# A change to a kernel

A Trainium2 kernel in raw Bass. Each change is traced through the code before it is run; then its result is given, and at the end why.

## The inputs

From the reference program:

~~~python
D_MODEL = 2048
BATCH = 1
SEQ = 256
DEPTH = 1
GRID_W = 64
CTX_LEN = 256
RWKV_HEADS = 16
RWKV_HEAD_DIM = 64
RWKV_WIDTH = RWKV_HEADS * RWKV_HEAD_DIM
DECAY_LORA = 96
ICL_LORA = 96
GATE_LORA = 64
RWKV_GN_EPS = 64e-5
GLA_HEADS = 4
GLA_KEY_DIM = 128
GLA_VAL_DIM = 256
GLA_QK_WIDTH = GLA_HEADS * GLA_KEY_DIM
GLA_V_WIDTH = GLA_HEADS * GLA_VAL_DIM
GLA_GATE_LORA = 16
GLA_TAU = 16.0
GLA_CHUNK = 64
GLA_NORM_EPS = 1e-5
D_FF_RAW = -(-8 * D_MODEL // 3)
D_FF = -(-D_FF_RAW // 256) * 256
NORM_EPS = 1e-6
RWKV_SPLITS = (RWKV_WIDTH, RWKV_WIDTH, RWKV_WIDTH, DECAY_LORA, DECAY_LORA, ICL_LORA, ICL_LORA, GATE_LORA)
GLA_SPLITS = (GLA_QK_WIDTH, GLA_QK_WIDTH, GLA_V_WIDTH, GLA_V_WIDTH, GLA_GATE_LORA, GLA_GATE_LORA)
RWKV_IN = sum(RWKV_SPLITS)
MIX_IN = RWKV_IN + sum(GLA_SPLITS)
N_IN = MIX_IN + 2 * D_MODEL
kernel_name = 'hybrid_rwkv7_gla_gated_dit_block'
~~~

The reference program's inputs, by name, type and shape:

~~~text
x: float32 [1, 256, 2048]
c: float32 [1, 2048]
ctx: float32 [1, 256, 2048]
c_ctx: float32 [2048]
ada_w: float32 [1, 2048, 12288]
ada_b: float32 [1, 12288]
norm_pre_mix: float32 [1, 2048]
norm_post_mix: float32 [1, 2048]
norm_pre_ffn: float32 [1, 2048]
norm_post_ffn: float32 [1, 2048]
w_in: float32 [1, 2048, 10720]
shift_mu: float32 [1, 3520]
rwkv_w0: float32 [1, 2, 1024]
rwkv_w2: float32 [1, 2, 96, 1024]
rwkv_a0: float32 [1, 2, 1024]
rwkv_a2: float32 [1, 2, 96, 1024]
rwkv_g2: float32 [1, 64, 1024]
rwkv_k_k: float32 [1, 1024]
rwkv_k_a: float32 [1, 1024]
rwkv_r_k: float32 [1, 16, 64]
rwkv_ln_g: float32 [1, 1024]
rwkv_ln_b: float32 [1, 1024]
w_rwkv_up: float32 [1, 1024, 2048]
gla_alpha_up: float32 [1, 2, 16, 512]
gla_alpha_b: float32 [1, 2, 512]
gla_norm_g: float32 [1, 1024]
w_gla_up: float32 [1, 1024, 2048]
w_out: float32 [1, 2048, 2048]
ffn_w_gate: float32 [1, 2048, 5632]
ffn_w_up: float32 [1, 2048, 5632]
ffn_w_down: float32 [1, 5632, 2048]
~~~

## The kernel

This version passes the check below. Parts that the changes do not touch are left out, as marked.

~~~python
import math
from contextlib import ExitStack
import concourse.bass as bass
from concourse import mybir
D = 2048
SEQ = 256
CTX = 256
GRID_W = 64
GRID_H = SEQ // GRID_W
RH, RD = 16, 64
RW = RH * RD
LORA = 96
GLORA = 64
GH, GK, GV = 4, 128, 256
GQW, GVW = GH * GK, GH * GV
GLR = 16
FF = 5632
P = 128
KT = D // P
TOK = CTX + SEQ
RWKV_IN = 3 * RW + 4 * LORA + GLORA
MIX_IN = RWKV_IN + 2 * GQW + 2 * GVW + 2 * GLR
PAIRS = RW // P
C = 64
NCH = TOK // C
NORM_EPS = 1e-6
# ... lines 27 to 47 left out
N_PX = 86
LORA_COLS = [3 * RW + LORA * n for n in range(5)]
LORA_TILES = [[(3 * RW + P * n, P)] for n in range(3)]
LORA_TILES += [[(3 * RW + 3 * P, RWKV_IN - 3 * RW - 3 * P), (RWKV_IN + 2 * GQW + 2 * GVW, 2 * GLR)]]
LORA_WIDE = [sum(w for _, w in tile) for tile in LORA_TILES]
def lora_rows(px, at, n):
    return px.rearrange("f p t -> (f p) t")[T_LORA * P + at:T_LORA * P + at + n, :]
RAW = 4
TILE = 2048
KH = 8
LATE = 2 * KT
LATE_N = 6 * KT - LATE
LATE_CW = 2048
LATE_FOLDS = LATE_N * P // LATE_CW
def b32(ap):
    return ap.bitcast(f32)
def hybrid_block(nc, A, out):
# ... lines 65 to 68 left out
    def sem(name):
        live.append(nc.alloc_semaphore(name=name))
        return live[-1]
# ... lines 72 to 86 left out
    px = dram("px_scratch", (N_PX, P, TOK))
# ... lines 88 to 93 left out
    def alloc(stack, name, shape, dt=f32):
        return stack.enter_context(nc.sbuf_tensor(name, shape, dt))
    def psum(stack, name, cols):
        cols = -(-cols // 512) * 512
        return stack.enter_context(nc.psum_tensor(name, [P, cols], f32))
    with top:
        ident = alloc(top, "ident", [P, P])
        ones = alloc(top, "ones", [P, P])
        head_ones = alloc(top, "head_ones", [P, P])
        prm = alloc(top, "prm", [P, PROWS * P])
        modv = alloc(top, "modv", [P, 6 * KT, 2])
# ... lines 105 to 108 left out
        def col(name, n=0, w=1):
            return prm[:, COL[name] + n:COL[name] + n + w]
        class Raw:
            def __init__(self, tag, slots):
                self.slots = slots
                self.landed = [nc.alloc_semaphore(name=f"{tag}_w_landed{n}") for n in range(RAW)]
# ... lines 115 to 134 left out
            def load(self, eng, src, m, t, shape):
                s = m % self.R
                if self.prefetched and isinstance(t, int) and t < self.R:
                    return
                if not (isinstance(t, int) and t < self.R):
                    lo = self.lo_odd if m % 2 else self.lo_even
                    eng.wait_ge(lo, halves(t, 1 - self.R // 2))
                w = shape[0] * shape[1]
                eng.dma_start(self.raw[:, s, 0:w].rearrange("p (k n) -> p k n", k=shape[0]), src)\
                   .then_inc(self.landed[s], 16)
            def load_beside(self, eng, sources, m, t):
                s, wide = m % self.R, sum(n for _, n in sources)
                eng.wait_ge(self.lo_odd if m % 2 else self.lo_even, halves(t, 1 - self.R // 2))
                at = 0
                for src, n in sources:
                    eng.dma_start(self.raw[:, s, 0:KT * wide].rearrange("p (k n) -> p k n", k=KT)[:, :, at:at + n], src)\
                       .then_inc(self.landed[s], 16)
                    at += n
# ... lines 153 to 157 left out
            def split_hi(self, act, m, t, w=TILE, extra=0):
                s = m % self.R
                act.wait_ge(self.landed[s], landings(t, self.landed_before + 16 * extra))
                if not (isinstance(t, int) and t < self.S):
                    act.wait_ge(self.used, t - self.S + 1)
                act.activation(self.hi[:, m % self.S, 0:w], self.raw[:, s, 0:w], ACT.Copy)\
                   .then_inc(self.hi_done, 1)
            def split_lo(self, eng, m, t, w=TILE):
                s = m % self.R
                eng.wait_ge(self.hi_done, t + 1)
                eng.tensor_tensor(self.lo[:, m % self.S, 0:w], self.raw[:, s, 0:w],
                                  b32(self.hi[:, m % self.S, 0:w]), ALU.subtract)\
                   .then_inc(self.lo_odd if m % 2 else self.lo_even, 1)
            def wait_split(self, pe, m, t):
                pe.wait_ge(self.lo_odd if m % 2 else self.lo_even, halves(t, 1))
        class Tile:
            def __init__(self, i, per, const):
                self.i, self.per, self.const = i, per, const
# ... lines 176 to 196 left out
        def mm3(pe, o, wh, wl, xh, xl, first, last):
            pe.matmul(o, wh, xh, start=first, stop=False)
            pe.matmul(o, wh, xl, start=False, stop=False)
            return pe.matmul(o, wl, xh, start=False, stop=last)
        def mm_wide(pe, o, wh, wl, x, k, first, last):
            both, hi = o.rearrange("p (a t) -> p a t", a=2), o[:, 0:SEQ]
# ... lines 203 to 207 left out
        ph_hx, ph_h = ExitStack(), ExitStack()
        tail_at = -(-nc.sbuf_base // 32) * 32
        with ph_hx:
# ... lines 211 to 220 stand in the diff
                raw.close()
                end_phase()
# ... lines 223 to 229 left out
def phase_inputs(nc, A, env):
    alloc, psum, sem, col = (env[k] for k in ("alloc", "psum", "sem", "col"))
    ident, ones, head_ones, prm, modv = (env[k] for k in ("ident", "ones", "head_ones", "prm", "modv"))
    h_hi, h_lo = env["h_hi"], env["h_lo"]
    one_minus_mu, half_mu, one_minus_ka = env["one_minus_mu"], env["half_mu"], env["one_minus_ka"]
    raw, siluc = env["raw"], env["siluc"]
# ... lines 236 to 251 left out
        q, at = COL[name], 0
# ... lines 253 to 256 left out
    s_const = sem("i_constants_made")
    s_prow = sem("i_param_rows_landed")
    s_prmT = sem("i_params_transposed")
    s_prm = sem("i_params_ready")
# ... lines 261 to 272 stand in the diff
    s_rowc = sem("i_ada_row_copied")
# ... lines 274 to 277 left out
    s_hh = sem("i_h_hi_ready")
    s_hl, s_hlo = sem("i_h_lo_even_ready"), sem("i_h_lo_odd_ready")
    ada = A["ada_w"].rearrange("a (k p) n -> p (a k) n", p=P)
    CW = 512
    PANELS = LATE * P // CW
    TILES = 4 * PANELS
    def panel(p):
        return p // 2 + PANELS // 2 * (p % 2)
    with ExitStack() as st:
        prow = alloc(st, "prow", [P, PROWS, P])
        xt = alloc(st, "xt", [P, 2, D])
        fm = alloc(st, "fm", [P, KT, TOK])
# ... lines 290 to 305 stand in the diff
            eng.tensor_tensor(h_lo[:, k, :], hbuf[:, k % 2, :], b32(h_hi[:, k, :]), ALU.subtract)\
               .then_inc(done_sem, 1)
        tokens = [(xt[:, 0], A["ctx"][0, 0:P, :]), (xt[:, 1], A["ctx"][0, P:2 * P, :]),
                  (x_rows[:, 0], A["x"][0, 0:P, :]), (x_rows[:, 1], A["x"][0, P:2 * P, :])]
        with nc.Block() as block:
# ... lines 311 to 333 left out
            def _(sp):
                for n, (to, src) in enumerate(tokens):
                    sp.dma_start(to, src).then_inc(s_xt[n], 16)
                for t in range(TILES):
                    if t >= RAW:
                        sp.wait_ge(s_used, t - RAW + 1)
# ... lines 340 to 345 stand in the diff
                    sp.dma_start(raw.slots[:, n].rearrange("p (k n) -> p k n", k=shape[0]), src)\
                      .then_inc(raw.landed[n], 16)
# ... lines 348 to 368 stand in the diff
                    for f in range(4):
# ... lines 370 to 381 stand in the diff
                for t in range(TILES):
                    p, q = t // 4, t % 4
                    pe.wait_ge(raw.landed[t % RAW], 16 * (t // RAW + 1))
                    for g in range(4):
# ... lines 386 to 430 stand in the diff
                dve.tensor_tensor(siluc[:].rearrange("p v k -> p (v k)"), c, sigc[:], ALU.mult)
# ... lines 432 to 438 stand in the diff
                dve.tensor_scalar(half_mu[:], mu, 0.5, None, ALU.mult)
                dve.tensor_scalar(one_minus_ka[:], col("rwkv_k_a", 0, PAIRS), -1.0, 1.0, ALU.mult, ALU.add)
                def row(p):
                    dve.wait_ge(s_used, 4 * p + 4)
                    if p >= 2:
                        dve.wait_ge(s_modp, p - 1)
                    dve.tensor_copy(rows[:, p % 2, :], p_row[p % 2][:]).then_inc(s_rowc, 1)
                def mod(p):
                    at = 4 * panel(p)
                    dve.wait_ge(s_modp, p + 1)
# ... lines 449 to 458 stand in the diff
                    dve.scalar_tensor_tensor(out=gain[:, at, :], in0=modv[:, KT + 4 * j:KT + 4 * j + 4, :], scalar=1.0,
# ... lines 460 to 466 stand in the diff
                        for v, lo in ((1, 0), (0, CTX)):
                            last = dve.tensor_scalar(hbuf[:, k % 2, lo:lo + CTX], fm[:, k, lo:lo + CTX],
                                                     gain[:, k, v:v + 1], modv[:, k, v:v + 1], ALU.mult, ALU.add)
# ... lines 470 to 488 stand in the diff
                    mod(2 * j + 1)
                    group(j)
# ... lines 491 to 497 left out
def phase_w_in(nc, A, env):
    alloc, psum, sem, Ring = (env[k] for k in ("alloc", "psum", "sem", "Ring"))
    h_hi, h_lo, px = env["h_hi"], env["h_lo"], env["px"]
# ... lines 501 to 517 stand in the diff
            for seg in W_IN_SEGMENTS:
                n = seg[1] // 2
# ... lines 520 to 523 left out
        def start(i, before):
            return isinstance(i, int) and i + before == 0
# ... lines 526 to 535 left out
        with nc.Block() as block:
            @block.sync
            def _(sp):
                def body(seg, i, before, prev):
                    for m in range(4):
# ... lines 541 to 544 left out
                        elif m < 3 and prev:
                            late.load(sp, prev[0], prev[1], 2 * m + 2, 2 * m + 4)
# ... lines 547 to 564 stand in the diff
                                  .rearrange("f p t -> p f t"), stage[:, g, :, toks(seg)]).then_inc(s_out[g], 16)
                def body(seg, i, before, prev):
                    for m in range(4):
                        ring.split_hi(act, m, tile_no(i, 4, m + 4 * before))
                        if m == 1 and not (isinstance(i, int) and i == 0):
# ... lines 570 to 583 stand in the diff
            def _(pool):
                def body(seg, i, before, prev):
# ... lines 586 to 603 stand in the diff
                            dve.wait_ge(s_evac, i * 2 + (2 * b + g))
                        dve.tensor_copy(low[:], both[:, :, SEQ:]).then_inc(s_low, 1)
                        dve.wait_ge(s_low, i * 2 + (2 * (wide_before(before) - back) + g + 1))
                        dve.tensor_tensor(stage[:, g, :, CTX:], both[:, :, 0:SEQ], low[:], ALU.add).then_inc(s_evac, 1)
                    else:
                        dve.tensor_copy(stage[:, g], both).then_inc(s_evac, 1)
                def body(seg, i, before, prev):
                    ring.split_lo(dve, 0, tile_no(i, 4, 4 * before))
                    if not (isinstance(i, int) and i == 0):
                        copy(seg, i, before, 1, 1)
# ... lines 614 to 648 stand in the diff
                def body(seg, i, before, prev):
                    ts = slice(0, TOK)
                    for g in range(2):
                        if not start(i, before):
                            pe.wait_ge(s_evac, i * 2 + (2 * before + g - 1))
                        for q in range(2):
                            m = 2 * g + q
                            ring.wait_split(pe, m, tile_no(i, 4, m + 4 * before))
                            s = m % ring.S
                            for f in range(2):
                                o = pp[g][:, f * TOK:(f + 1) * TOK]
                                for k in range(KH):
                                    at = slice(k * 256 + f * P, k * 256 + (f + 1) * P)
                                    kk = KH * q + k
                                    if seg[2]:
                                        last = mm_wide(pe, o, ring.hi[:, s, at], ring.lo[:, s, at], h_x, kk, kk == 0,
                                                       kk == KT - 1)
                                        continue
# ... lines 667 to 689 stand in the diff
        alloc, sem = env["alloc"], env["sem"]
        self.w = A["ada_w"].rearrange("a (k p) n -> p (a k) n", p=P)
        self.c, self.acc = env["siluc"], env["late_acc"]
        self.raw = env["hx"][:].rearrange("p (a k) t -> p a (k t)", a=2)
        self.landed = [sem(f"late_ada_landed{n}") for n in range(2)]
        self.used = sem("late_ada_used")
        self.base, n = {}, 0
        for key, seg in enumerate(W_IN_SEGMENTS):
            self.base[key] = n
            n += len(LATE_STEPS[key]) * (seg[1] // 2)
    def steps(self, seg, i, lo, hi, back=0):
# ... lines 701 to 709 left out
    def load(self, eng, seg, i, lo, hi, back=0):
        for i, c, t, kk, cg in self.steps(seg, i, lo, hi, back):
            if not (isinstance(i, int) and t < 2):
                eng.wait_ge(self.used, i * c + (t - 1))
            at = LATE * P + cg * LATE_CW
            eng.dma_start(self.raw[:, t % 2], self.w[:, bass.ds(kk, 1), at:at + LATE_CW]
                          .rearrange("p k n -> p (k n)")).then_inc(self.landed[t % 2], 16)
    def accumulate(self, dve, seg, i, lo, hi):
        for i, c, t, kk, cg in self.steps(seg, i, lo, hi):
# ... lines 719 to 731 left out
    def __init__(self, stack, env, A):
        nc, alloc = env["nc"], env["alloc"]
        self.w = A["w_in"].rearrange("a (k p) n -> p (a k) n", p=P)
        self.hx, self.px, self.live = env["hx"], env["px"], env["live"]
        self.raw = alloc(stack, "gate_w", [P, 2, TILE])
        self.stage = alloc(stack, "gate_stage", [P, self.STAGES, SEQ])
        self.landed = [nc.alloc_semaphore(name=f"gate_w_landed{n}") for n in range(2)]
        self.used = nc.alloc_semaphore(name="gate_w_used")
        self.copied = nc.alloc_semaphore(name="gate_copied")
        self.stored = [nc.alloc_semaphore(name=f"gate_stored{n}") for n in range(self.STAGES)]
    def begin(self, first, tiles, banks):
        self.first, self.tiles, self.banks = first, tiles, banks
# ... lines 744 to 746 left out
    def load(self, eng, t):
        t += self.first
        if t >= 2:
            eng.wait_ge(self.used, t - 1)
        at = MIX_IN + P * t
        eng.dma_start(self.raw[:, t % 2].rearrange("p (k n) -> p k n", k=KT), self.w[:, :, at:at + P])\
           .then_inc(self.landed[t % 2], 16)
# ... lines 754 to 766 left out
        at = self.first + t
# ... lines 768 to 773 left out
        at = self.first + t
# ... lines 775 to 781 left out
    alloc, psum, sem, col, px = (env[k] for k in ("alloc", "psum", "sem", "col", "px"))
# ... lines 783 to 795 left out
    s_kx, s_sq, s_ss, s_mx, s_nrm = (sem(f"r_{n}") for n in
                                     ("k_scaled", "k_squared", "k_square_sums", "norm_floored", "norm_ready"))
# ... lines 798 to 836 left out
        gates = env["gates"].begin(GLA_GATES, 2 * KT - GLA_GATES - Gates.SCAN,
                      [psum(st, f"r_pg{n}", 512) for n in range(2)])
# ... lines 839 to 851 left out
                def load(j):
                    if j >= 2:
                        sp.wait_ge(s_mk, j - 1)
                        sp.wait_ge(s_nk, j - 1)
                        sp.wait_ge(s_nr, j - 1)
                    for n, t in enumerate((T_K, T_V)):
                        sp.dma_start(pad[:, j % 2, n, :, 1:SEQ + 1], px[t + j].rearrange("p (s t) -> p s t", s=2))\
                          .then_inc(s_in[j % 2], 16)
                    sp.dma_start(rpad[:, j % 2, 1:SEQ + 1], px[T_R + j, :, CTX:]).then_inc(s_in[j % 2], 16)
# ... lines 861 to 1069 left out
    alloc, psum, sem = (env[k] for k in ("alloc", "psum", "sem"))
# ... lines 1071 to 1099 left out
        xt = pair_of("xt", [U8, C])
# ... lines 1101 to 1105 left out
        S = pair_of("S", [U8, C])
# ... lines 1107 to 1112 left out
        gates = env["gates"].begin(2 * KT - Gates.SCAN, Gates.SCAN, [pb[1][:, 0:BANK]])
# ... lines 1114 to 1246 left out
                def turn(c, d, l, src):
                    dve.transpose(turned[d][:], src).then_inc(sm("turned", d), 1)
                    dve.wait_ge(sm("turned", d), c * GROW + (l + 1))
                    dve.tensor_tensor(quads(step[d][:]), quads(turned[d][:]), mask(LEVEL + l, d), ALU.mult)\
                       .then_inc(sm("step", d), 1)
# ... lines 1252 to 1595 left out
def phase_gla(nc, A, out, env):
    alloc, psum, sem, col, px = (env[k] for k in ("alloc", "psum", "sem", "col", "px"))
    ident, ones, yb_d = (env[k] for k in ("ident", "ones", "yb_d"))
    BT = SEQ // P
    LEVELS = 8
    VT = GVW // P
    ORDER = [(l, d) for l in range(LEVELS) for d in range(2)]
    (s_w, s_lx, s_q, s_k, s_v, s_g, s_zero, s_z, s_zc, s_abs, s_exp, s_ln, s_la, s_b, s_qp, s_kp, s_vp, s_vt, s_vtc,
     s_be, s_bx, s_kc, s_kt, s_ktc, s_S, s_Sc, s_qb, s_qbm, s_diff, s_e, s_Q, s_K, s_att, s_sel, s_sel2, s_o, s_oc,
     s_osq, s_oss, s_std, s_sqrt, s_rec, s_sig, s_silu, s_yb1, s_yb, s_st, s_v2, s_mask) = \
# ... lines 1606 to 1617 left out
    with ExitStack() as st:
# ... lines 1619 to 1632 left out
        B = [alloc(st, f"B{d}", [P, GH, TOK]) for d in range(2)]
# ... lines 1634 to 1639 stand in the diff
        K = alloc(st, "K", [P, 2, GH, SEQ])
# ... lines 1641 to 1644 left out
        pl = [psum(st, f"pl{n}", 512) for n in range(4)]
        po = [psum(st, f"po{n}", 512) for n in range(4)]
        s_lp, s_lc = sem("g_late_sums"), sem("g_late_modulation_ready")
# ... lines 1648 to 1653 stand in the diff
                sp.wait_ge(s_zero, 1)
                for d in range(2):
                    sp.dma_start(up[GLR * d:GLR * d + GLR, d, :], A["gla_alpha_up"][0, d]).then_inc(s_w, 16)
# ... lines 1657 to 1665 stand in the diff
                sp.dma_start(gr[:], rows(T_GG, VT, CTX)).then_inc(s_g, 16)
                for t in range(2, GLA_GATES):
# ... lines 1668 to 1763 left out
            def _(dve):
# ... lines 1765 to 1770 left out
                dve.tensor_reduce(fold[:], ident[:].rearrange("p (b j) -> p j b", j=32).unsqueeze(1)
                                  .broadcast_to([P, 4, 32, 4]), mybir.AxisListType.X, ALU.add).then_inc(s_fold, 1)
# ... lines 1773 to 1783 stand in the diff
                                             in0=zb[d][:].rearrange("p h t -> p (h t)"), scalar=0.0,
# ... lines 1785 to 1844 left out
                dve.reciprocal(rec, rec).then_inc(s_rec, 1)
# ... lines 1846 to 1852 left out
                for f in range(VT):
                    dve.wait_ge(s_yb1, f + 1)
# ... lines 1855 to 1867 stand in the diff
                    if n >= 4:
# ... lines 1869 to 1875 stand in the diff
                    if n < 4:
# ... lines 1877 to 1943 left out
                for h in range(GH):
                    pe.wait_ge(s_osq, h + 1)
                    for f in range(2):
# ... lines 1947 to 1953 stand in the diff
    return p[:].rearrange("p (f a t) -> p f a t", f=2, a=2)[:, :, part]
# ... lines 1955 to 1964 left out
    psum, sem, Ring, col, ident, ones = (env[k] for k in ("psum", "sem", "Ring", "col", "ident", "ones"))
    tile_no, bodies, mm_wide, modv, px = (env[k] for k in ("tile_no", "bodies", "mm_wide", "modv", "px"))
    post_d, head_ones, row_d = (env[k] for k in ("post_d", "head_ones", "row_d"))
    s_pin, s_mean, s_cen, s_sq, s_var, s_ve, s_sqrt, s_rec, s_spread, s_gn, s_aff, s_b, s_y, s_pick = \
# ... lines 1969 to 1974 left out
    s_gcol, s_gcst, s_row, s_x, s_o, s_osq, s_og, s_ms_sum, s_ms, s_std, s_r, s_x1, s_x1sq, s_diag, s_T, s_hb, s_hhi, s_hlo = (sem(f"o_{n}") for n in (
            "gain_columns", "gain_rows_stored", "gain_row_landed", "x_landed", "out_ready", "out_squared", "out_gained",
            "squares_added", "mean_squares", "std", "rstd", "x1_ready", "x1_squared", "diagonals", "h_transposed", "h_ready", "h_hi",
            "h_lo"))
# ... lines 1979 to 1992 left out
    sq = place("b_sq", 80, [P, PAIRS, SEQ])
    post = place("b_post", 88, [P, 2 * PAIRS, SEQ])
    gated = place("m_gated", 104, [P, KT, SEQ])
    low = place("m_low", 120, [P, 2, SEQ])
    gate = place("m_gate", 122, [P, 2, 2, SEQ])
    work = place("m_work", 126, [P, 2, 2, SEQ])
    row = place("o_gain_row", 64, [P, D])
# ... lines 2000 to 2005 left out
    stage = place("f_stage", 130, [P, 2, SEQ])
    x = place("o_x", 132, [P, 2, D])
    hb = place("o_h", 148, [P, 2, 2, SEQ])
    junk = place("o_junk", 152, [P, 512])
    junk_x = place("o_junk_x", 82, [P, 512])
    diag = place("o_diag", 154, [P, 2, P])
# ... lines 2012 to 2016 left out
    stat = place("o_stat", 81, [P, 4, 5])
# ... lines 2018 to 2026 left out
        ring = Ring(st, "m", raw, 0, parts=(slots, m_lo_ring))
# ... lines 2028 to 2493 left out
                def turn(p, b):
                    if p >= 4:
                        pe.wait_ge(s_hb, 2 * p - 6)
                    for f in range(2):
                        k = 2 * p + f
                        at = f * SEQ + b * P
                        last = pe.matmul(pT[p % 4][:, at:at + P], x[:, b, k * P:(k + 1) * P], diag[:, b, :],
                                         start=True, stop=True)
                    if b:
                        last.then_inc(s_T, 1)
# ... lines 2504 to 2574 left out
    alloc, end_phase = env["alloc"], env["end_phase"]
    tail_at, gates = env["tail_at"], env["gates"]
# ... lines 2577 to 2582 left out
        raw = env["Raw"]("t", place("t_w_raw", -32, [P, RAW, TILE]))
# ... lines 2584 to 2627 left out
def kernel(**inputs):
# ... lines 2629 to 2632 left out
    arrays, A = {}, {}
    for name in _INS:
        a = np.ascontiguousarray(inputs[name])
        arrays[f"in_{name}"] = a
        A[name] = nc.dram_tensor(f"in_{name}", a.shape, mybir.dt.from_np(a.dtype), kind="ExternalInput").ap()
    for name, a in consts().items():
        arrays[name] = a
        A[name] = nc.dram_tensor(name, a.shape, f32, kind="ExternalInput").ap()
# ... lines 2641 to 2644 left out
~~~

## The check

Each version is built for the chip and then run in the instruction-level simulator with its race detector on. The run must end, and the outputs must be finite and agree with the reference within bounds. A version can fail by a data race, a semaphore race, a deadlock, NaN or inf, wrong values, a read of memory that it has not written, or a refusal by the build. The simulator fills memory that was never written with NaN and refuses most reads of bytes that still belong to an earlier tile.

## Change 1, to the kernel above

~~~diff
--- before.py
+++ after.py
@@ -211,10 +211,12 @@
             hx = alloc(ph_hx, "h_of_x", [P, KT, SEQ])
             late_sum = alloc(ph_hx, "late_sum", [P, LATE_N * P // 32])
             with ph_h:
-                late_acc = alloc(ph_h, "late_acc", [P, LATE_N * P])
                 h_pair = alloc(ph_h, "h", [P, 2, KT, TOK], f32r)
                 h_hi, h_lo = h_pair[:, 0], h_pair[:, 1]
                 raw = Raw("h", alloc(ph_h, "h_w_raw", [P, RAW, TILE]))
+                late_at = nc.sbuf_base + 4 * (2 * RAW * TILE + 2 * SEQ)
+                late_acc = nc.alloc_sbuf_tensor_at("late_acc", [P, LATE_N * P], f32, offset=late_at)
+                early = EarlyLora(ph_h, locals(), A)
                 phase_inputs(nc, A, locals())
                 end_phase()
                 phase_w_in(nc, A, locals())
@@ -261,12 +263,14 @@
     s_xt = [sem(f"i_tokens_landed{n}") for n in range(4)]
     s_xT = sem("i_tokens_transposed")
     s_fm = sem("i_tokens_evacuated")
-    s_sq = sem("i_squares_ready")
-    s_ss = sem("i_square_sums_added")
-    s_ssall = sem("i_square_sums_ready")
+    s_sq = sem("i_squares_summed")
+    s_ms = sem("i_mean_squares_ready")
     s_std = sem("i_std_ready")
     s_rstd = sem("i_rstd_ready")
-    s_nrm = sem("i_normalised")
+    s_diag = sem("i_diagonals_ready")
+    s_ew = [sem(f"i_early_w_landed{n}") for n in range(2)]
+    s_ehi, s_elo, s_eused = sem("i_early_w_hi"), sem("i_early_w_lo"), sem("i_early_w_used")
+    early = env["early"]
     s_sig = sem("i_c_sigmoid")
     s_sc = sem("i_c_silu")
     s_used = sem("i_ada_tile_used")
@@ -290,16 +294,18 @@
         c_cols = alloc(st, "c_cols", [P, KT, 32])
         sigc = alloc(st, "sigc", [P, 2 * KT])
         sel = alloc(st, "sel", [P, 2])
-        sq = env["late_acc"][:].rearrange("p (k t) -> p k t", k=KT)
         x_rows = env["hx"][:].rearrange("p k t -> p (k t)").rearrange("p (n d) -> p n d", n=2)
-        rstd = alloc(st, "rstd", [P, TOK])
+        stat = alloc(st, "i_stat", [P, 2, 4])
+        diag = alloc(st, "i_diag", [P, 4, P])
         hbuf = alloc(st, "hbuf", [P, 2, TOK])
         rows = alloc(st, "ada_rows", [P, 2, CW])
         gain = alloc(st, "gain", [P, KT, 2])
         p_row = [psum(st, f"p_row{n}", CW) for n in range(2)]
         p_col = psum(st, "p_col", 512)
-        p_xT = [psum(st, f"p_xT{n}", TOK) for n in range(2)]
-        p_ss = psum(st, "p_ss", TOK)
+        p_xT = early.banks[2:4]
+        e_n = early.WIDE * KT // early.GROUPS
+        e_raw = [xt[:, n, 0:e_n] for n in range(2)]
+        junk = fm[:].rearrange("p k t -> p (k t)")
         def low(eng, k, done_sem):
             eng.wait_ge(s_h, k + 1)
             eng.wait_ge(s_hh, k + 1)
@@ -340,6 +346,13 @@
                     at = panel(t // 4) * CW
                     sp.dma_start(raw.slots[:, t % RAW].rearrange("p (k n) -> p k n", k=4),
                                  ada[:, 4 * (t % 4):4 * (t % 4) + 4, at:at + CW]).then_inc(raw.landed[t % RAW], 16)
+                    if t % 8 == 7:
+                        j = t // 8
+                        if j == 0:
+                            sp.wait_ge(s_xT, 16)
+                        if j >= 2:
+                            sp.wait_ge(s_elo, j - 1)
+                        early.load(sp, e_raw[j % 2], j, s_ew[j % 2])
                 sources, shape = first_w_in(A)
                 for n, src in enumerate(sources):
                     sp.wait_ge(s_used, TILES - RAW + 1 + n)
@@ -348,21 +361,25 @@
             @block.tensor
             def _(pe):
                 pe.wait_ge(s_const, 3)
-                def turn(n):
-                    pe.wait_ge(s_xt[n], 16)
-                    for g in range(4):
-                        b = 4 * n + g
-                        if b >= 2:
-                            pe.wait_ge(s_fm, b - 1)
-                        for f in range(4):
-                            last = pe.transpose(p_xT[b % 2][:, f * P:(f + 1) * P],
-                                                tokens[n][0][:, (4 * g + f) * P:(4 * g + f + 1) * P], ident[:])
-                        last.then_inc(s_xT, 1)
-                def square_sums(q):
-                    pe.wait_ge(s_sq, q + 1)
-                    for k in range(4 * q, 4 * q + 4):
-                        last = pe.matmul(p_ss[:], ones[:], sq[:, k, :], start=k == 0, stop=k == KT - 1)
-                    last.then_inc(s_ss, 1)
+                def turn(b):
+                    g, n = b // 4, b % 4
+                    if b >= 2:
+                        pe.wait_ge(s_fm, b - 1)
+                    for f in range(4):
+                        last = pe.matmul(p_xT[b % 2][:, f * P:(f + 1) * P],
+                                         tokens[n][0][:, (4 * g + f) * P:(4 * g + f + 1) * P], diag[:, n, :],
+                                         start=True, stop=True)
+                    last.then_inc(s_xT, 1)
+                def early_product(j, o):
+                    if o == 0:
+                        pe.wait_ge(s_elo, j + 1)
+                        pe.wait_ge(s_fm, 16)
+                        pe.wait_ge(s_hh, 4 * j + 4)
+                        pe.wait_ge(s_hl, 2 * j + 2)
+                        pe.wait_ge(s_hlo, 2 * j + 2)
+                    last = early.multiply(pe, j, o)
+                    if o == 3:
+                        last.then_inc(s_eused, 1)
                 def columns(p):
                     pe.wait_ge(s_rowc, p + 1)
                     pe.wait_ge(s_modc, p)
@@ -370,12 +387,13 @@
                         last = pe.matmul(p_col[:, 2 * f:2 * f + 2], rows[:, p % 2, f * P:(f + 1) * P], sel[:],
                                          start=True, stop=True)
                     last.then_inc(s_modp, 1)
-                turn(0)
                 pe.wait_ge(s_prow, 16 * len(pieces))
                 for r in range(PROWS):
                     last = pe.transpose(p_col[:, r * P:(r + 1) * P], prow[:, r, :], ident[:])
                 last.then_inc(s_prmT, 1)
-                turn(1)
+                pe.wait_ge(s_diag, 4)
+                for b in range(4):
+                    turn(b)
                 pe.wait_ge(s_const, 10)
                 pe.wait_ge(s_prm, 1)
                 pe.wait_ge(s_sc, 1)
@@ -386,45 +404,60 @@
                         last = pe.matmul(p_row[p % 2][32 * g:32 * g + 32, :], c_cols[:, 4 * q + g, :],
                                          raw.slots[:, t % RAW, g * CW:(g + 1) * CW], start=q == 0, stop=q == 3)
                     last.then_inc(s_used, 1)
-                    if t < 2:
-                        turn(2 + t)
-                    if 4 <= t < 8:
-                        square_sums(t - 4)
+                    if t < 6:
+                        turn(4 + 2 * t)
+                        turn(5 + 2 * t)
                     if q == 0 and p:
                         columns(p - 1)
+                    if t >= 12 and t % 8 >= 4 and t < TILES - 2:
+                        early_product(t // 8 - 1, t % 4)
                 columns(PANELS - 1)
+                for o in (2, 3):
+                    early_product(PANELS // 2 - 2, o)
             @block.scalar
             def _(act):
                 act.wait_ge(s_const, 1)
                 for tile, row, n, w, src in pieces:
                     act.dma_start(prow[row:row + n, tile, 0:w], src).then_inc(s_prow, 16)
+                for n in range(4):
+                    act.wait_ge(s_xt[n], 16)
+                    act.activation(junk[:, n * D:(n + 1) * D], tokens[n][0], ACT.Square, accum_out=stat[:, 0, n:n + 1])\
+                       .then_inc(s_sq, 1)
+                act.wait_ge(s_ms, 1)
+                act.activation(stat[:, 1, :], stat[:, 1, :], ACT.Sqrt).then_inc(s_std, 1)
                 act.wait_ge(s_prm, 1)
                 act.activation(sigc[:], prm[:, COL["c"]:COL["c"] + 2 * KT], ACT.Sigmoid).then_inc(s_sig, 1)
-                act.wait_ge(s_fm, 16)
-                for q in range(4):
-                    act.activation(sq[:, 4 * q:4 * q + 4, :], fm[:, 4 * q:4 * q + 4, :], ACT.Square).then_inc(s_sq, 1)
-                act.wait_ge(s_ssall, 1)
-                act.activation(rstd[:], rstd[:], ACT.Sqrt).then_inc(s_std, 1)
                 for k in range(KT):
                     if k % 4 == 0:
-                        act.wait_ge(s_nrm, k // 4 + 1)
+                        act.wait_ge(s_fm, k + 4)
                         act.wait_ge(s_gain, k // 4 + 1)
                     for v, lo in ((1, 0), (0, CTX)):
                         last = act.activation(h_hi[:, k, lo:lo + CTX], fm[:, k, lo:lo + CTX], ACT.Identity,
                                               bias=modv[:, k, v:v + 1], scale=gain[:, k, v:v + 1])
                     last.then_inc(s_hh, 1)
+                    if k % 4 == 3:
+                        j = k // 4
+                        act.wait_ge(s_ew[j % 2], 32 * (j // 2 + 1))
+                        if j >= 2:
+                            act.wait_ge(s_eused, j - 1)
+                        act.activation(early.hi[:, j % 2], e_raw[j % 2], ACT.Copy).then_inc(s_ehi, 1)
             @block.vector
             def _(dve):
                 def evac(b):
+                    g, n = b // 4, b % 4
                     dve.wait_ge(s_xT, b + 1)
-                    dve.tensor_copy(fm[:, 4 * (b % 4):4 * (b % 4) + 4, (b // 4) * P:(b // 4 + 1) * P],
+                    dve.tensor_copy(fm[:, 4 * g:4 * g + 4, n * P:(n + 1) * P],
                                     p_xT[b % 2][:].rearrange("p (f t) -> p f t", f=4)).then_inc(s_fm, 1)
-                for b in range(4):
-                    evac(b)
                 dve.wait_ge(s_prmT, 1)
                 dve.tensor_copy(prm[:], p_col[:, 0:PROWS * P]).then_inc(s_prm, 1)
-                for b in range(4, 6):
-                    evac(b)
+                dve.wait_ge(s_sq, 4)
+                dve.tensor_scalar(stat[:, 1, :], stat[:, 0, :], 1.0 / D, NORM_EPS, ALU.mult, ALU.add).then_inc(s_ms, 1)
+                dve.wait_ge(s_std, 1)
+                dve.reciprocal(stat[:, 1, :], stat[:, 1, :]).then_inc(s_rstd, 1)
+                dve.wait_ge(s_rstd, 1)
+                dve.wait_ge(s_const, 3)
+                for n in range(4):
+                    dve.tensor_scalar(diag[:, n, :], ident[:], stat[:, 1, n:n + 1], None, ALU.mult).then_inc(s_diag, 1)
                 dve.wait_ge(s_prm, 1)
                 dve.wait_ge(s_sig, 1)
                 c = prm[:, COL["c"]:COL["c"] + 2 * KT]
@@ -432,7 +465,7 @@
                 dve.wait_ge(s_const, 4)
                 dve.tensor_tensor(c_cols[:, :, 0:2].rearrange("p k v -> p v k"), c.rearrange("p (v k) -> p v k", v=2),
                                   sigc[:].rearrange("p (v k) -> p v k", v=2), ALU.mult).then_inc(s_sc, 1)
-                for b in range(6, 16):
+                for b in range(16):
                     evac(b)
                 mu = prm[:, COL["mu"]:COL["mu"] + 29]
                 dve.tensor_scalar(one_minus_mu[:], mu, -1.0, 1.0, ALU.mult, ALU.add)
@@ -449,10 +482,6 @@
                     dve.tensor_tensor(modv[:, at:at + 4, :], p_col[:, 0:8].rearrange("p (f v) -> p f v", v=2),
                                       col("ada_b", at, 4).unsqueeze(2).broadcast_to([P, 4, 2]), ALU.add)\
                        .then_inc(s_modc, 1)
-                def normalised(j):
-                    at = slice(4 * j, 4 * j + 4)
-                    dve.tensor_tensor(fm[:, at, :], fm[:, at, :], rstd[:].unsqueeze(1).broadcast_to([P, 4, TOK]),
-                                      ALU.mult).then_inc(s_nrm, 1)
                 def group(j):
                     dve.wait_ge(s_modc, 2 * j + 2)
                     at = slice(4 * j, 4 * j + 4)
@@ -460,7 +489,7 @@
                                              in1=col("norm_pre_mix", 4 * j, 4).unsqueeze(2).broadcast_to([P, 4, 2]),
                                              op0=ALU.add, op1=ALU.mult).then_inc(s_gain, 1)
                     dve.wait_ge(s_gain, j + 1)
-                    dve.wait_ge(s_nrm, j + 1)
+                    dve.wait_ge(s_fm, 16)
                     for k in range(4 * j, 4 * j + 4):
                         if k >= 2:
                             dve.wait_ge(s_hlo if k % 2 else s_hl, k // 2)
@@ -470,19 +499,10 @@
                         last.then_inc(s_h, 1)
                         if k % 2 == 0:
                             low(dve, k, s_hl)
-                row(0)
-                mod(0)
-                dve.wait_ge(s_ss, 4)
-                dve.tensor_scalar(rstd[:], p_ss[:], 1.0 / D, NORM_EPS, ALU.mult, ALU.add).then_inc(s_ssall, 1)
-                row(1)
-                dve.wait_ge(s_std, 1)
-                dve.reciprocal(rstd[:], rstd[:]).then_inc(s_rstd, 1)
-                dve.wait_ge(s_rstd, 1)
-                normalised(0)
-                mod(1)
-                group(0)
-                for j in range(1, 4):
-                    normalised(j)
+                    dve.wait_ge(s_ehi, j + 1)
+                    dve.tensor_tensor(early.lo[:, j % 2], e_raw[j % 2], b32(early.hi[:, j % 2]), ALU.subtract)\
+                       .then_inc(s_elo, 1)
+                for j in range(4):
                     row(2 * j)
                     mod(2 * j)
                     row(2 * j + 1)
@@ -501,17 +521,18 @@
     tile_no, bodies, mm3, mm_wide = (env[k] for k in ("tile_no", "bodies", "mm3", "mm_wide"))
     h_x = env["h_pair"][:, :, :, CTX:]
     s_low, s_hx = sem("w_in_low_half_copied"), sem("w_in_h_of_x_rejoined")
-    s_flip, s_fold = sem("w_in_late_transposed"), sem("w_in_late_folded")
-    hx, late_acc, late_sum = env["hx"], env["late_acc"], env["late_sum"]
+    s_early, s_ecopy = sem("w_in_lora_made"), sem("w_in_lora_copied")
+    hx, early = env["hx"], env["early"]
     s_evac = sem("w_in_group_copied")
     s_out = [sem(f"w_in_group_stored{g}") for g in range(2)]
     w = A["w_in"].rearrange("a (k p) n -> p (a k) n", p=P)
     n_bodies = sum(s[1] for s in W_IN_SEGMENTS) // 2
     with ExitStack() as st:
         ring = Ring(st, "p", env["raw"], LATE * P // 512 * 4)
-        stage = alloc(st, "stage", [P, 2, 2, TOK])
+        low = alloc(st, "p_low", [P, 2, SEQ])
+        assert nc.sbuf_base == env["late_at"]
+        stage = nc.alloc_sbuf_tensor_at("stage", [P, 2, 2, TOK], f32, offset=env["late_at"] + 4 * LATE_N * P)
         late = LateModulation(st, env, A)
-        low = alloc(st, "p_low", [P, 2, SEQ])
         pp = [psum(st, f"p_in{g}", 2 * TOK) for g in range(2)]
         def segments(eng, body):
             before, prev = 0, None
@@ -547,18 +568,12 @@
                         elif m == 3:
                             late.load(sp, seg, i, 0, 2)
                 segments(sp, body)
-                for n, tile in enumerate(LORA_TILES):
-                    t = 4 * n_bodies + n
-                    ring.load_beside(sp, [(w[:, :, c:c + wide], wide) for c, wide in tile], t, t)
             @block.scalar
             def _(act):
                 def store_lora(n):
-                    act.wait_ge(s_evac, 2 * n_bodies + n + 1)
-                    act.dma_start(lora_rows(px, P * n, LORA_WIDE[n]), stage[0:LORA_WIDE[n], n % 2, 0, :])\
+                    act.wait_ge(s_ecopy, n + 1)
+                    act.dma_start(lora_rows(px, P * n, LORA_WIDE[n]), stage[0:LORA_WIDE[n], n % 2, n // 2, :])\
                        .then_inc(s_out[n % 2], 16)
-                def split_lora(n):
-                    t = 4 * n_bodies + n
-                    ring.split_hi(act, t, t, KT * LORA_WIDE[n], len(LORA_TILES[n]) - 1)
                 def store(seg, i, before, g, back=0):
                     act.wait_ge(s_evac, i * 2 + (2 * (before - back) + g + 1))
                     act.dma_start(px[bass.ds(i * 4 + (seg[3] + 2 * g - 4 * back), 2), :, toks(seg)]
@@ -570,14 +585,12 @@
                             store(seg, i, before, 1, 1)
                         elif m == 1 and prev:
                             store(*prev, 1)
+                    if start(i, before):
+                        for n in range(4):
+                            store_lora(n)
                     store(seg, i, before, 0)
                 last = segments(act, body)
-                for n in range(3):
-                    split_lora(n)
                 store(*last, 1)
-                split_lora(3)
-                for n in range(4):
-                    store_lora(n)
                 for g in range(2):
                     act.wait_ge(s_out[g], 16 * (n_bodies + 2))
             @block.gpsimd
@@ -586,18 +599,14 @@
                     for m in (1, 3):
                         ring.split_lo(pool, m, tile_no(i, 4, m + 4 * before))
                 segments(pool, body)
-                for n in (1, 3):
-                    t = 4 * n_bodies + n
-                    ring.split_lo(pool, t, t, KT * LORA_WIDE[n])
-                pool.wait_ge(s_fold, LATE_FOLDS)
+                pool.wait_ge(late.used, len(LATE_ORDER))
                 pool.tensor_tensor(hx[:, KH:], b32(h_hi)[:, KH:, CTX:], b32(h_lo)[:, KH:, CTX:], ALU.add).then_inc(s_hx, 1)
             @block.vector
             def _(dve):
                 def copy(seg, i, before, g, back=0):
                     b = before - back
                     dve.wait_ge(ring.used, i * 4 + (4 * b + 2 * g + 2))
-                    if not start(i, b):
-                        dve.wait_ge(s_out[g], i * 16 + 16 * b)
+                    dve.wait_ge(s_out[g], i * 16 + (16 * b + 32))
                     both = pp[g][:].rearrange("p (f t) -> p f t", f=2)
                     if seg[2]:
                         if g or not start(i, b):
@@ -614,35 +623,20 @@
                     elif prev:
                         copy(*prev, 1)
                     late.accumulate(dve, seg, i, 0, 4)
+                    if start(i, before):
+                        for n, wide in enumerate(LORA_WIDE):
+                            dve.wait_ge(s_early, n + 1)
+                            dve.tensor_copy(stage[0:wide, n % 2, n // 2, :], early.banks[n][0:wide, 0:TOK])\
+                               .then_inc(s_ecopy, 1)
                     ring.split_lo(dve, 2, tile_no(i, 4, 2 + 4 * before))
+                    if isinstance(i, int) and i + before == n_bodies - 1:
+                        dve.wait_ge(late.used, len(LATE_ORDER))
+                        dve.tensor_tensor(hx[:, 0:KH], b32(h_hi)[:, 0:KH, CTX:], b32(h_lo)[:, 0:KH, CTX:], ALU.add)\
+                           .then_inc(s_hx, 1)
                     copy(seg, i, before, 0)
                     late.accumulate(dve, seg, i, 4, 8)
-                def fold(n):
-                    dve.wait_ge(late.used, len(LATE_ORDER))
-                    if n >= 2:
-                        dve.wait_ge(s_fold, n - 1)
-                    dve.transpose(late.raw[:, n % 2], late_acc[:, n * LATE_CW:(n + 1) * LATE_CW]).then_inc(s_flip, 1)
-                    dve.wait_ge(s_flip, n + 1)
-                    w_f = LATE_CW // 32
-                    dve.tensor_reduce(late_sum[:, n * w_f:(n + 1) * w_f],
-                                      late.raw[:, n % 2].rearrange("p (b i) -> p b i", i=32),
-                                      mybir.AxisListType.X, ALU.add).then_inc(s_fold, 1)
                 last = segments(dve, body)
-                for n in (0, 2):
-                    t = 4 * n_bodies + n
-                    ring.split_lo(dve, t, t, KT * LORA_WIDE[n])
                 copy(*last, 1)
-                for n, wide in enumerate(LORA_WIDE):
-                    if n < LATE_FOLDS // 2:
-                        fold(2 * n)
-                        fold(2 * n + 1)
-                    if n == LATE_FOLDS // 2:
-                        dve.wait_ge(s_fold, LATE_FOLDS)
-                        dve.tensor_tensor(hx[:, 0:KH], b32(h_hi)[:, 0:KH, CTX:], b32(h_lo)[:, 0:KH, CTX:], ALU.add)\
-                           .then_inc(s_hx, 1)
-                    dve.wait_ge(ring.used, 4 * n_bodies + n + 1)
-                    dve.wait_ge(s_out[n % 2], 16 * (n_bodies + n // 2))
-                    dve.tensor_copy(stage[0:wide, n % 2, 0, :], pp[n % 2][0:wide, 0:TOK]).then_inc(s_evac, 1)
                 dve.wait_ge(s_hx, 2)
             @block.tensor
             def _(pe):
@@ -667,23 +661,42 @@
                                     last = mm3(pe, o, ring.hi[:, s, at], ring.lo[:, s, at], h_hi[:, kk, ts],
                                                h_lo[:, kk, ts], kk == 0, kk == KT - 1)
                             last.then_inc(ring.used, 1)
+                for n in range(len(LORA_TILES)):
+                    early.multiply(pe, early.GROUPS - 1, n).then_inc(s_early, 1)
                 segments(pe, body)
-                for n, wide in enumerate(LORA_WIDE):
-                    t = 4 * n_bodies + n
-                    pe.wait_ge(s_evac, 2 * n_bodies + n - 1)
-                    ring.wait_split(pe, t, t)
-                    for k in range(KT):
-                        at = slice(k * wide, (k + 1) * wide)
-                        last = mm3(pe, pp[n % 2][0:wide, 0:TOK], ring.hi[:, t % ring.S, at],
-                                   ring.lo[:, t % ring.S, at], h_hi[:, k, :], h_lo[:, k, :], k == 0, k == KT - 1)
-                    last.then_inc(ring.used, 1)
-LATE_STEPS = {0: [(1, 0, 0, cg) for cg in range(2)],
+LATE_STEPS = {0: [(1, 0, 0, cg) for cg in range(3)],
               1: [(2, 2 + dk, 0, cg) for dk in range(2) for cg in range(4)],
-              2: [(0, 0, 0, cg) for cg in (2, 3)],
+              2: [(0, k, 0, 3) for k in range(2)],
               3: [(2, 10 + dk, 0, cg) for dk in range(2) for cg in range(4)],
-              4: [(0, 1, 1, 2)]}
+              4: []}
 LATE_ORDER = [(k0 + per * i, cg + step * i) for n, seg in enumerate(W_IN_SEGMENTS) for i in range(seg[1] // 2)
               for per, k0, step, cg in LATE_STEPS[n]]
+class EarlyLora:
+    GROUPS = 4
+    WIDE = sum(LORA_WIDE)
+    def __init__(self, stack, env, A):
+        nc, psum, at = env["nc"], env["psum"], env["late_at"]
+        self.w = A["w_in"].rearrange("a (k p) n -> p (a k) n", p=P)
+        self.mm3, self.h_hi, self.h_lo = env["mm3"], env["h_hi"], env["h_lo"]
+        n = self.WIDE * KT // self.GROUPS
+        self.hi = nc.alloc_sbuf_tensor_at("early_w_hi", [P, 2, n], f32r, offset=at)
+        self.lo = nc.alloc_sbuf_tensor_at("early_w_lo", [P, 2, n], f32r, offset=at + 4 * LATE_CW * 2)
+        self.banks = [psum(stack, f"p_early{o}", TOK) for o in range(len(LORA_TILES))]
+    def load(self, eng, raw, j, landed):
+        k4 = KT // self.GROUPS
+        to = raw.rearrange("p (k n) -> p k n", k=k4)
+        at = 0
+        for c, wide in ((LORA_COLS[0], RWKV_IN - LORA_COLS[0]), (RWKV_IN + 2 * GQW + 2 * GVW, 2 * GLR)):
+            eng.dma_start(to[:, :, at:at + wide], self.w[:, k4 * j:k4 * j + k4, c:c + wide]).then_inc(landed, 16)
+            at += wide
+    def multiply(self, pe, j, o):
+        k4 = KT // self.GROUPS
+        for k in range(k4):
+            at = slice(k * self.WIDE + P * o, k * self.WIDE + P * o + LORA_WIDE[o])
+            kk = k4 * j + k
+            last = self.mm3(pe, self.banks[o][0:LORA_WIDE[o], 0:TOK], self.hi[:, j % 2, at], self.lo[:, j % 2, at],
+                            self.h_hi[:, kk, :], self.h_lo[:, kk, :], kk == 0, kk == KT - 1)
+        return last
 class LateModulation:
     def __init__(self, st, env, A):
         assert sorted(LATE_ORDER) == [(k, cg) for k in range(KT) for cg in range(LATE_N * P // LATE_CW)]
@@ -1634,6 +1647,7 @@
         kc = alloc(st, "kc", [P, GH, CTX])
         kct = alloc(st, "kct", [P, GH, BT, P])
         S = [alloc(st, f"g_S{d}", [P, GH, GV]) for d in range(2)]
+        assert nc.sbuf_base == env["late_at"]
         qb = [alloc(st, f"qb{d}", [P, GH, SEQ]) for d in range(2)]
         E = alloc(st, "E", [P, 2, GH, SEQ])
         Q = alloc(st, "Q", [P, 2, GH, SEQ])
@@ -1648,6 +1662,8 @@
         gates = env["gates"].begin(0, GLA_GATES, po)
         fold = alloc(st, "late_fold", [P, 4, 32])
         s_fold = sem("g_late_fold_made")
+        s_flip, s_flat = sem("g_late_transposed"), sem("g_late_folded")
+        late_acc, late_sum = env["late_acc"], env["late_sum"]
         with nc.Block() as block:
             @block.sync
             def _(sp):
@@ -1657,9 +1673,9 @@
                 sp.dma_start(lx[:], lora_rows(px, RWKV_IN - 3 * RW, 2 * GLR)).then_inc(s_lx, 16)
                 def rows(t0, n, lo):
                     return px[t0:t0 + n, :, lo:].rearrange("f p t -> p f t")
+                gates.load(sp, 0)
                 sp.dma_start(kr[:], rows(T_GK, GH, 0)).then_inc(s_k, 16)
                 sp.dma_start(vr[:], rows(T_GV, VT, 0)).then_inc(s_v, 16)
-                gates.load(sp, 0)
                 gates.load(sp, 1)
                 sp.dma_start(qr[:], rows(T_GQ, GH, CTX)).then_inc(s_q, 16)
                 sp.dma_start(gm[:], A["gla_masks"]).then_inc(s_mask, 16)
@@ -1773,11 +1789,16 @@
                 done(dve.memset(keep[:], 1.0))
                 done(dve.memset(keep[:].rearrange("p h (s t) -> p (h s) t", s=2)[:, :, 0:1], 0.0))
                 done(dve.memset(one[:], 1.0))
-                dve.wait_ge(s_lp, 1)
-                for c in range(4):
-                    q4 = slice(32 * c, 32 * c + 32)
-                    dve.tensor_tensor(env["modv"][q4, LATE:, 0], po[0][q4, c * LATE_N:(c + 1) * LATE_N],
-                                      col("ada_b", LATE, LATE_N)[q4], ALU.add).then_inc(s_lc, 1)
+                for n in range(LATE_FOLDS):
+                    if n >= 2:
+                        dve.wait_ge(s_flat, n - 1)
+                    flipped = B[n % 2][:].rearrange("p h t -> p (h t)")
+                    dve.transpose(flipped, late_acc[:, n * LATE_CW:(n + 1) * LATE_CW]).then_inc(s_flip, 1)
+                    dve.wait_ge(s_flip, n + 1)
+                    w_f = LATE_CW // 32
+                    dve.tensor_reduce(late_sum[:, n * w_f:(n + 1) * w_f], flipped.rearrange("p (b i) -> p b i", i=32),
+                                      mybir.AxisListType.X, ALU.add).then_inc(s_flat, 1)
+                dve.wait_ge(s_flat, LATE_FOLDS)
                 for d in range(2):
                     dve.wait_ge(s_ln, d + 1)
                     dve.scalar_tensor_tensor(out=zb[d][:].rearrange("p h t -> p (h t)"),
@@ -1855,13 +1876,14 @@
                     dve.tensor_tensor(vp[:, f, :].rearrange("p (r c) -> p r c", c=GRID_W),
                                       o[:, f, :].rearrange("p (c r) -> p r c", r=GRID_H),
                                       gr[:, f, :].rearrange("p (r c) -> p r c", c=GRID_W), ALU.mult).then_inc(s_yb, 1)
+                dve.wait_ge(s_lp, 1)
+                for c in range(4):
+                    q4 = slice(32 * c, 32 * c + 32)
+                    dve.tensor_tensor(env["modv"][q4, LATE:, 0], pl[0][q4, c * LATE_N:(c + 1) * LATE_N],
+                                      col("ada_b", LATE, LATE_N)[q4], ALU.add).then_inc(s_lc, 1)
+                dve.wait_ge(s_lc, 4)
             @block.tensor
             def _(pe):
-                pe.wait_ge(s_fold, 1)
-                for c in range(4):
-                    last = pe.matmul(po[0][:, c * LATE_N:(c + 1) * LATE_N], fold[:].rearrange("p c j -> p (c j)"),
-                                     env["late_sum"][:].rearrange("p (n c) -> p c n", c=4)[:, c], start=True, stop=True)
-                last.then_inc(s_lp, 1)
                 pe.wait_ge(s_w, 32)
                 pe.wait_ge(s_lx, 16)
                 for n in range(2 * GH):
@@ -1869,7 +1891,6 @@
                         pe.wait_ge(s_zc, n - 3)
                     pe.matmul(pl[n % 4][:], up[:, n // GH, (n % GH) * P:(n % GH + 1) * P], lx[:], start=True, stop=True)\
                       .then_inc(s_z, 1)
-                pe.wait_ge(s_lc, 4)
                 gates.multiply(pe, 0, 16)
                 pe.wait_ge(s_v, 16)
                 for n in range(2 * VT * BT // 4):
@@ -1947,7 +1968,15 @@
                         last = pe.matmul(pl[h][:, 0:SEQ], ones[:], osq[:, 2 * h + f, :], start=f == 0, stop=f == 1)
                     last.then_inc(s_oss, 1)
                 pe.wait_ge(s_oc, VT // 2)
-                gates.multiply(pe, 112 + 7 * len(ORDER), 64)
+                gates.multiply(pe, 112 + 7 * len(ORDER), 16)
+                pe.wait_ge(s_fold, 1)
+                pe.wait_ge(s_flat, LATE_FOLDS)
+                pe.wait_ge(s_std, GH)
+                for c in range(4):
+                    last = pe.matmul(pl[0][:, c * LATE_N:(c + 1) * LATE_N], fold[:].rearrange("p c j -> p (c j)"),
+                                     late_sum[:].rearrange("p (n c) -> p c n", c=4)[:, c], start=True, stop=True)
+                last.then_inc(s_lp, 1)
+                gates.multiply(pe, 112 + 7 * len(ORDER) + 16, 48)
 def weights(t):
     return t[0, :, :].rearrange("(k p) n -> p k n", p=P)
 def two_banks(p, part):
~~~

### Trace

1. Hunks in order.
- Allocation: `late_acc` leaves the stack for a fixed offset `late_at`. `EarlyLora` is built in `ph_h`.
- `phase_inputs` semaphores: `s_ms`, `s_diag`, `s_ew`, `s_ehi`, `s_elo`, `s_eused` are added; `s_ss`, `s_ssall`, `s_nrm` go.
- Input buffers: `stat` and `diag` replace `rstd`, `p_xT` becomes `early.banks[2:4]`, `e_raw` lies in `xt`, `junk` in `fm`.
- Input SP, PE, ACT and DVE streams: rstd is folded into the transposes through `diag`; LoRA products for groups j=0..2 run between ada tiles.
- `phase_w_in`: LoRA tiles leave the ring, `stage` sits at `late_at` + 32 KiB, LoRA copies and stores move to the first body, the late fold goes, and `hx` is rejoined in the last body.
- PE in `phase_w_in`: `early.multiply(pe, early.GROUPS - 1, n)` opens the stream. `LATE_STEPS` is redistributed.
- `phase_gla`: the fold moves in and the late modulation moves later; `gates.load` 0 moves; the gate multiply splits 16+48.

2. Offsets. `late_at` is the base plus 4*(2*4*2048 + 2*256) = 67584 bytes. `late_acc` is 64*128*4 = 32768 bytes. `WIDE` = 3*128 + 96 = 480, so n = 480*16/4 = 1920. `early_w_hi` is [2, 1920] at `late_at`: words 0..3839 of `late_acc`. `early_w_lo` starts at word 4096 and ends at 7935. Both overlay `late_acc`. The SBUF sum equals the old one: the same buffers are placed in another order.

3. Does the `phase_inputs` stack reach `late_at`? At most 2048 (prow) + 16384 + 32768 + 2048 (c_cols) + 128 + 2048 (diag) + 4096 + 4096 and some small tiles gives about 64 KB, below 67584; the printed allocations clear it.

4. PSUM. Inputs: 4 early + 2 `p_row` + 1 `p_col` = 7 banks. `phase_w_in`: 4 early + 2*2 `pp` = 8. Both fit.

5. Is `fm` used as `junk` safely? ACT writes 4*2048 words, exactly `fm`. The first `evac` follows `s_xT`, behind `s_diag`, behind DVE's `dve.wait_ge(s_sq, 4)`. Ordered. PE's missing `s_xt` wait is covered by the same chain, since ACT waits on all four token landings.

6. Turns: b=0..3 run before the tile loop, then 4+2t and 5+2t for t=0..5 reach b=15. SP waits for `s_xT` 16 at t=7; PE at t=5 needs only tiles already issued. `p_xT[b % 2]` reuse waits on `s_fm` b-1. The product `tokens.T @ diag` gives transposed rows scaled per token, and `evac` puts them at g=b//4, n=b%4, which matches. ACT's `s_fm` k+4 for group k//4 is right.

7. Early products, TILES=32: j=0 at t=12..15, j=1 at 20..23, j=2 at t=28, 29 and after the loop. j=0 needs `s_elo` 1, set at the end of `group(0)`, which needs `mod(1)` and therefore `columns(1)`, issued at t=8. Group 1 needs `columns(3)` at t=16, group 2 needs `columns(5)` at t=24. No cycle. Slot reuse: `act.wait_ge(s_eused, j - 1)` guards hi, and lo follows through `s_ehi`. Raw reuse waits on `s_elo` j-1. Two loads of 16 match `32 * (j // 2 + 1)`. Banks 2 and 3 are free once `s_fm` is 16, and PE waits for that.

8. Now group j=3. It is multiplied in `phase_w_in`, PE first:
`for n in range(len(LORA_TILES)): early.multiply(pe, early.GROUPS - 1, n).then_inc(s_early, 1)`.
It reads slot 1: hi words 1920..3839, lo words 4096+1920 = 6016 to 7935. That is 4 outputs * 4 k * 3 = 48 matmuls.

9. Who writes those words meanwhile? In DVE's first body the order is `ring.split_lo(dve, 0, ...)`, no copy, `late.accumulate(dve, seg, i, 0, 4)`, and only then `if start(i, before):` with `dve.wait_ge(s_early, n + 1)`. `LATE_STEPS[0]` gives (0,0), (0,1), (0,2) at i=0. With `LATE_CW` 2048 these write `late_acc` words 0..2047, 2048..4095 and 4096..6143. They overlap hi slot 1 at 1920..3839 and lo slot 1 at 6016..6143.

10. Does anything hold the accumulate behind PE? `split_lo` waits on `hi_done`; ACT's `split_hi` for t=0 waits only for landing, as t is below S. SP's `late.load(sp, seg, i, 0, 2)` for t<2 skips the `used` wait, and the first ring loads are prefetched. The accumulate's body is left out, but the diff leaves it unchanged. The first PE increments of this phase are `s_early` itself, and `ring.used` comes later. No printed line puts the DVE write after the matmul reads. As the Trainium skill's architecture page says, engines run in parallel and are ordered only through semaphores. So DVE's write to words 1920..2047 and PE's read of hi slot 1 are unordered: a write-after-read race. The end of `phase_inputs` cannot help, since both accesses come after it.

11. Could the third step be late enough anyway? Step 2's load waits on the next body's ring load, which waits for tile 0's lo half, a DVE event; still nothing from PE. Steps 0 and 1 suffice in any case.

12. Remaining `phase_w_in` counts: `s_out[g]` receives 32 from the LoRA stores before the first group store of body 0, and `copy` waits 16N + 32; the end waits 16*(n_bodies+2). Consistent. `s_hx` reaches 2 only if the last body has an integer index; `bodies` is left out.

13. Late steps: seg 0 (2 bodies) covers cg 0..2 for k 0, 1, and seg 2 covers cg 3 for k 0, 1. All 64 pairs are covered. How the accumulate picks its first write per cg is left out.

14. GLA: `qb`, E, Q, K fill exactly 32 KiB over `late_acc`. DVE finishes the folds before it makes `zb`, on which the decay chain rests. The B scratch is guarded by `s_flat`. `pl[0]` reuse waits on `s_std` GH, whose reader lines are left out.

15. Forecast: the inputs phase holds. The first fault met is the opening of `phase_w_in`, where DVE accumulates into `late_acc` while PE still reads group 3's LoRA weights in the same bytes. It is a race on every schedule as far as ordering goes, so the race detector should report it before any wrong value is compared.

Verdict before the run: it fails with a data race (chance of passing: 9 in 100).

### Result

The version deadlocked.

~~~text
DeadlockException: Deadlock detected!
simulate(): machine quiescent with 24 timeline(s) still parked — deadlock:
  core 0 I-134: parked on SemWait { wait: SyncWait { sync_type: semaphore, id: 112, ant_name: Some("i_tokens_transposed"), wait_mode: sem_ge_imm, wait_value: Some(16), wait_reg: None }, receive_overhead_ns: 0 }
  core 0 I-305: parked on SemWait { wait: SyncWait { sync_type: semaphore, id: 127, ant_name: Some("i_ada_row_copied"), wait_mode: sem_ge_imm, wait_value: Some(1), wait_reg: None }, receive_overhead_ns: 12 }
  core 0 I-697: parked on SemWait { wait: SyncWait { sync_type: semaphore, id: 130, ant_name: Some("i_gain_ready"), wait_mode: sem_ge_imm, wait_value: Some(1), wait_reg: None }, receive_overhead_ns: 8 }
  core 0 I-793: parked on SemWait { wait: SyncWait { sync_type: semaphore, id: 112, ant_name: Some("i_tokens_transposed"), wait_mode: sem_ge_imm, wait_value: Some(15), wait_reg: None }, receive_overhead_ns: 7 }
[cut]
~~~

## Trying a fix

The message shows waits for `i_tokens_transposed` at 16 and 15, and for `i_ada_row_copied` at 1. SP wants 16 before its first early load. DVE wants 15, so it sits in `evac(14)`. PE wants the row copy inside `columns(0)`. The new turn schedule issues b = 12 and 13 at t = 4, fourteen in all, and then `columns(0)` in the same iteration. `row(0)` follows all sixteen evacuations on DVE, but turns 14 and 15 stand at t = 5, behind `columns(0)`: a cycle that step 6 missed. All turns must be issued before t = 4's columns; three per tile over t = 0..3 give b = 4..15. The race of steps 8 to 10 stays behind it: `late.accumulate` must follow the `s_early` waits.

~~~diff
--- before.py
+++ after.py
@@ -405,7 +405,7 @@
                                          raw.slots[:, t % RAW, g * CW:(g + 1) * CW], start=q == 0, stop=q == 3)
                     last.then_inc(s_used, 1)
-                    if t < 6:
-                        turn(4 + 2 * t)
-                        turn(5 + 2 * t)
+                    if t < 4:
+                        for b in range(4 + 3 * t, 7 + 3 * t):
+                            turn(b)
                     if q == 0 and p:
                         columns(p - 1)
@@ -623,5 +623,4 @@
                     elif prev:
                         copy(*prev, 1)
-                    late.accumulate(dve, seg, i, 0, 4)
                     if start(i, before):
                         for n, wide in enumerate(LORA_WIDE):
@@ -629,4 +628,5 @@
                             dve.tensor_copy(stage[0:wide, n % 2, n // 2, :], early.banks[n][0:wide, 0:TOK])\
                                .then_inc(s_ecopy, 1)
+                    late.accumulate(dve, seg, i, 0, 4)
                     ring.split_lo(dve, 2, tile_no(i, 4, 2 + 4 * before))
                     if isinstance(i, int) and i + before == n_bodies - 1:
~~~

Turn 15 is now issued at t = 3, so DVE reaches `row(0)` and both `columns(0)` and SP's first early load are released. Turns still alternate banks behind `s_fm`. In `phase_w_in` DVE waits for `s_early` 4 before its first accumulate, and PE's opening products wait for nothing there, so no cycle appears. No buffer grows and no count moves. The remaining risk is a fault in the GLA fold or in the left-out accumulate. Chance of passing: 80 in 100.

The patched version passed the check.

The run confirms the turn schedule: the deadlock is gone and the check passes, though the patched version was not run on a chip. The turn hunk cures the cycle. No run tested the turn hunk without the `late.accumulate` hunk, so the race is not proven. That hunk gives up the overlap of the first accumulates with PE's group-3 products. "All turns must be issued before t = 4's columns" is too strong: `row(0)` could move ahead of `evac(14)`.

## Why change 1 failed

The deciding rule comes from the code: each engine's stream runs in order, and each of the two waits needs an increment that lies behind the other. The Trainium skill's debugging page lists unsatisfiable semaphore waits as a cause of hangs, so a chip would hang as well (not run).

The replaced kernel was protected because `turn(2 + t)` for `t < 2` made all its blocks by t=1.

The trace in hindsight. Step 6 counted the turns up to t=5 and said that PE there "needs only tiles already issued". It assumed that nothing else in the loop body could block PE between t=4 and t=5. The context lines `if q == 0 and p:` and `columns(p - 1)` follow the turns directly. Setting `pe.wait_ge(s_rowc, p + 1)` beside the widened `for b in range(16):` ahead of `row(0)` would have shown 14 against 15.

Step 7 said "No cycle" after tracing `columns(1)`, 3 and 5, but never `columns(0)` at t=4. Step 15's "the inputs phase holds" rests on both, and so does its false claim that the first fault met lies at the opening of `phase_w_in`.

The race of steps 8 to 10 is a sound reading of the printed lines, but most of the bodies of `accumulate` and `steps` is left out, the race lies behind the deadlock, and no run shows it. The patched version does not have it: its first `late.accumulate(dve, seg, i, 0, 4)` follows all four `s_early` waits.

To carry over. When a change moves one engine's production later in its stream, list every other wait that now stands before that production, and check that no such wait's increment sits, on another engine, behind a wait for production that is still to come.
